# A change to a kernel

A Trainium2 kernel in raw Bass. Each change is traced through the code before it is run; then its result is given, and at the end why.

## The inputs

From the reference program:

~~~python
D_MODEL = 2048
BATCH = 1
SEQ = 256
DEPTH = 1
CHUNK = 64
Q_BLOCK = 128
D_MIX = D_MODEL
M_HEADS = 4
M_DV = D_MIX // 2 // M_HEADS
M_DQK = M_DV // 2
M_QK = 2 * M_HEADS * M_DQK
CONV_W = 4
A_HEADS = 4
A_DV = D_MIX // 2 // A_HEADS
A_DQK = A_DV // 2
D_FF = -(-8 * D_MODEL // (3 * 256)) * 256
RMS_EPS = 1e-6
NEG = -1e30
IN_SIZES = (M_QK, M_HEADS * M_DV, M_HEADS * M_DV, M_HEADS, M_HEADS,
            A_HEADS * 2 * A_DQK, A_HEADS * 2 * A_DQK, A_HEADS * A_DV)
N_IN = sum(IN_SIZES)
kernel_name = 'hymba_mlstm_diffattn_block'
_drawn_inputs = setup_inputs
def setup_inputs(seed: int = 0) -> dict:
    key = jax.random.key(seed)
    ks = jax.random.split(key, 20)
    f32 = jnp.float32
    def nrm(k, shape, scale):
        return jax.random.normal(k, shape, f32) * scale
    return {
        'x': nrm(ks[0], (BATCH, SEQ, D_MODEL), 1.0),
        'norm1_w': 1.0 + nrm(ks[1], (DEPTH, D_MODEL), 0.02),
        'w_in': nrm(ks[2], (DEPTH, D_MODEL, N_IN), D_MODEL ** -0.5),
        'conv_w': nrm(ks[3], (DEPTH, CONV_W, M_QK), CONV_W ** -0.5),
        'conv_b': nrm(ks[4], (DEPTH, M_QK), 0.02),
        'i_bias': nrm(ks[5], (DEPTH, M_HEADS), 0.1),
        'f_bias': jnp.linspace(3.0, 6.0, M_HEADS, dtype=f32)[None, :] + nrm(ks[6], (DEPTH, M_HEADS), 0.1),
        'm_norm_w': 1.0 + nrm(ks[7], (DEPTH, M_HEADS, M_DV), 0.02),
        'q_norm_w': 1.0 + nrm(ks[8], (DEPTH, A_DQK), 0.02),
        'k_norm_w': 1.0 + nrm(ks[9], (DEPTH, A_DQK), 0.02),
        'lambda_q1': nrm(ks[10], (DEPTH, A_DQK), 0.1),
        'lambda_k1': nrm(ks[11], (DEPTH, A_DQK), 0.1),
        'lambda_q2': nrm(ks[12], (DEPTH, A_DQK), 0.1),
        'lambda_k2': nrm(ks[13], (DEPTH, A_DQK), 0.1),
        'a_norm_w': 1.0 + nrm(ks[14], (DEPTH, A_HEADS, A_DV), 0.02),
        'w_out': nrm(ks[15], (DEPTH, D_MIX, D_MODEL), D_MIX ** -0.5),
        'norm2_w': 1.0 + nrm(ks[16], (DEPTH, D_MODEL), 0.02),
        'w_gate': nrm(ks[17], (DEPTH, D_MODEL, D_FF), D_MODEL ** -0.5),
        'w_up': nrm(ks[18], (DEPTH, D_MODEL, D_FF), D_MODEL ** -0.5),
        'w_down': nrm(ks[19], (DEPTH, D_FF, D_MODEL), D_FF ** -0.5),
    }
def setup_inputs(seed=0):
    import zlib
    import numpy as np
    out = dict(_drawn_inputs(seed))
    spreads = {}
    factors = {'conv_b': 8.0,
     'i_bias': 8.0,
     'm_norm_w': 8.0,
     'q_norm_w': 4.743,
     'k_norm_w': 4.469,
     'a_norm_w': 5.546,
     'norm2_w': 4.558}
    for name, (base, spread) in spreads.items():
        noise = np.random.default_rng([zlib.crc32(name.encode()), seed]).standard_normal(out[name].shape)
        drawn = base * np.exp(spread * noise) if base else spread * noise
        out[name] = __import__('jax').numpy.asarray(drawn.astype(out[name].dtype))
    for name, factor in factors.items():
        out[name] = (out[name] * factor).astype(out[name].dtype)
    return out
~~~

## The kernel

This version passes the check below. Parts that the changes do not touch are left out, as marked.

~~~python
import math
from collections import namedtuple
from contextlib import ExitStack
import numpy as np
import concourse.bass as bass
from concourse import mybir
F32 = mybir.dt.float32
F32R = mybir.dt.float32r
ALU = mybir.AluOpType
ACT = mybir.ActivationFunctionType
AX = mybir.AxisListType
P = 128
SEQ = 256
TT = SEQ // P
D = 2048
KT = D // P
D_FF = 5632
KF = D_FF // P
NG = 512
CH = 2 * NG
HEADS = 4
DQK = 128
DV = 256
CONV_W = 4
EPS = 1e-6
NEG = -1e30
LAM_INIT = 0.8 - 0.6 * math.exp(-0.3 * 0)
SCALE = DQK ** -0.5
RAW = 8
SPLIT = 4
WARM = 8
C_MQK, C_MV, C_MO, C_IF = 0, 1024, 2048, 3072
C_AQ, C_AK, C_AV = 3080, 4104, 5128
G_AQ, G_AK, G_AV, G_MQ, G_MK, G_MV, G_MO = 0, 2, 4, 6, 7, 8, 10
IN_COLS = [C_AQ + NG * g for g in range(6)] + [NG * g for g in range(6)]
IF_W = 16
GC = KT // 2
IN_CHUNKS = len(IN_COLS) * GC
OUT0 = IN_CHUNKS
OUT_GROUPS = D // NG
FF0 = OUT0 + OUT_GROUPS * GC
FF_SLICES = D_FF // NG
FF_CHUNKS = 2 * GC
DOWN0 = FF0 + FF_SLICES * FF_CHUNKS
CHUNKS = DOWN0 + 2 * KF
Step = namedtuple("Step", "kind index load part pair")
SLICE_ORDER = "ggggPguPuPuuu"
HALF = SLICE_ORDER.count("g")
N_PAIRS = SLICE_ORDER.count("P")
PAIR_K = (8, 10, 6)
PLAIN_K = [k for k in range(0, KT, 2) if k not in PAIR_K]
FIRST_ORDER = "ggguuPgPgPuuu"
DOWN_PAIRS = ((18, 22, 26, 30, 34), (6, 10, 14, 18, 22, 26, 30, 34))
SUM_BLOCKS = (slice(4, 6), slice(6, 8), slice(3, 9, 5), slice(1, 3))
SUM_AT = (5, 9, 13, 17)
E7, E5, E6, E3 = range(4)
def sum_place(k):
    m = k // 4
    g = next(g for g in range(4) if m in range(*SUM_BLOCKS[g].indices(KF // 4)))
    return g, list(range(*SUM_BLOCKS[g].indices(KF // 4))).index(m)
def plan():
    steps = [Step("one", n, n, 0, 0) for n in range(FF0)]
    load, pair, starts = FF0, 0, []
    def add_pair(index):
        nonlocal load, pair
        for part in range(4):
            steps.append(Step("pair", index, load, part, pair))
        load, pair = load + 2, pair + 1
    for i in range(FF_SLICES):
        starts.append(len(steps))
        count = {"g": 0, "u": 0, "P": 0}
        for kind in SLICE_ORDER if i else FIRST_ORDER:
            if kind == "P":
                add_pair(count["P"])
# ... lines 75 to 78 left out
    for p in range(2):
        starts.append(len(steps))
        k = 0
        while k < KF:
            if k in DOWN_PAIRS[p]:
                add_pair(k)
                k += 2
            else:
                steps.append(Step("one", k, load, 0, 0))
                load, k = load + 1, k + 1
    return steps, starts
PLAN, STARTS = plan()
SLICE_START, DOWN_START = STARTS[:FF_SLICES], STARTS[FF_SLICES:]
STEPS = SLICE_START[2] - SLICE_START[1]
LAST_USE = {st.load + (st.part == 3): n for n, st in enumerate(PLAN) if st.kind != "pair" or st.part >= 2}
PAIR_END = [max(c for c in range(STEPS) if PLAN[n + c].kind in ("pair", "g")) for n in SLICE_START]
EVAC_AT = 20
DOWN_PAIR_END = [max([n for n in range(DOWN_START[p], len(PLAN)) if PLAN[n].kind == "pair"
                      and (p or n < DOWN_START[1])], default=0) for p in range(2)]
R_N1, R_N2, R_MN, R_AN, R_CW, R_CB, R_QN, R_KN, R_LAM = 0, 16, 32, 40, 48, 80, 88, 89, 90
N_PAR = 94
AT_GATES, AT_GATE_TURN, AT_ROWS, AT_COLS = 10, 14, 18, 28
AT_SCORE = [39 + 5 * h for h in range(HEADS)]
AT_PT = [p + 4 for p in AT_SCORE]
AT_PV = [p + 5 for p in AT_SCORE]
AT_Y = [p + 7 for p in AT_SCORE]
AT_CONV = [GC * (G_MQ + 1) + 9, GC * (G_MK + 1) + 7]
AT_SILU = [AT_CONV[0] + 4, AT_CONV[1] + 2]
AT_MS = [73 + 4 * h for h in range(HEADS)]
AT_MPV = [p + 4 for p in AT_MS]
AT_MY = [94, 99]
LAG = 3
def hybrid_block_kernel(nc, x, x_turned, params, gate_bias, gate_w, weights, out):
    ctx = ExitStack()
    with ctx:
        def sb(name, shape, dt=F32, stack=ctx, parts=P):
            return stack.enter_context(nc.sbuf_tensor(name, [parts] + shape, dt))
        def sem(name):
            return ctx.enter_context(nc.semaphore(name))
# ... lines 118 to 123 left out
        stage = sb("stage", [TT, NG])
# ... lines 125 to 202 left out
        av = sb("av", [TT, HEADS * DV], F32, attn)
        attn.close()
        lstm = ExitStack()
        conv = sb("conv", [HEADS, SEQ], F32, lstm)
        mq = sb("mq", [HEADS, SEQ], F32, lstm)
        mk = sb("mk", [HEADS, SEQ], F32, lstm)
        m_num = sb("m_num", [TT, HEADS, DV + 1], F32, lstm)
        lstm.close()
        mix.close()
        ff = ExitStack()
        hid_hi = sb("hid_hi", [KF, SEQ], F32R, ff)
        hid_lo = sb("hid_lo", [KF, SEQ], F32R, ff)
        third_hi = sb("third_hi", [NG], F32R, ff)
        third_lo = sb("third_lo", [NG], F32R, ff)
        sum_hi = hid_hi[:, KF - 4:KF, :].rearrange("p k s -> p (k s)")
        sum_lo = hid_lo[:, KF - 4:KF, :].rearrange("p k s -> p (k s)")
        down_hi = act_hi[:].rearrange("p k s -> p (k s)")
        down_lo = act_lo[:].rearrange("p k s -> p (k s)")
        ff.close()
        acc = [ctx.enter_context(nc.psum_tensor(f"acc{i}", [P, NG], F32)) for i in range(4)]
        aux = [ctx.enter_context(nc.psum_tensor(f"aux{i}", [P, NG], F32)) for i in range(4)]
        e_step = sem("e_step")
        e_summed = sem("e_summed")
        e_hi_done = sem("e_hi_done")
        e_lo_done = sem("e_lo_done")
        t13_ready = sem("t13_ready")
# ... lines 229 to 232 left out
        evac_step = sem("evac_step")
        third_ready = sem("third_ready")
        third_step = sem("third_step")
        third_hi_done = sem("third_hi_done")
        third_lo_done = sem("third_lo_done")
# ... lines 238 to 250 left out
        lo_done = sem("lo_done")
        chunk_used = sem("chunk_used")
# ... lines 253 to 324 left out
        x1_ready = sem("x1_ready")
# ... lines 326 to 339 left out
        neg_rows = nc.dram_tensor("neg_rows", (HEADS, SEQ), F32, kind="Internal").ap()
# ... lines 341 to 346 left out
        def _(sp):
            def load(n, slot):
                sp.dma_start(w_raw[:, slot:slot + 1, :], w_t[:, n, :]).then_inc(raw_landed[slot], 16)
            sp.dma_start(xt[:, xt_parts[0], :], x_turned[:, xt_parts[0], :]).then_inc(xt_landed[0], 16)
            sp.dma_start(w_raw[:, 0:1, 0:NG], w_t[:, 0:1, 0:NG]).then_inc(first_landed, 16)
            sp.dma_start(w_raw[:, 0:1, NG:CH], w_t[:, 0:1, NG:CH]).then_inc(raw_landed[0], 16)
            for n in range(1, 8):
                if n < 5:
# ... lines 355 to 394 left out
        CONSTS = 8
        parts = (slice(0, P), slice(P, P + SEQ))
        def wif_half(j):
            return w_if_parts[:, 0:KT * IF_W].rearrange("p (k c) -> p k c", k=KT)[:, :, 8 * j:8 * j + 8]
        @block.tensor
        def _(pe):
            def chunk(n, slot, banks, kts, width, hi, lo, first, last, by_bank=False, is_first=False):
                pe.wait_ge(*((first_lo, 1) if is_first else (lo_done, n + 1)))
                for j in range(width):
# ... lines 404 to 420 left out
            def turn(src, banks, done):
                for t in range(TT):
                    for b in range(4):
                        mm = pe.transpose(banks[t][:, P * b:P * (b + 1)], src[:, t, P * b:P * (b + 1)], ident[:])
                    mm.then_inc(done, 1)
            def gates():
                pe.wait_ge(wif_lo, 1)
                pe.wait_ge(const_ready, CONSTS)
                pe.wait_ge(x_lo_done, KT)
                for k in range(KT):
                    w = w_if_parts[:, IF_W * k:IF_W * k + P]
                    pe.matmul(aux[2][:, 0:SEQ], w, act_hi[:, k, :], start=(k == 0), stop=False)
                    pe.matmul(aux[2][:, 0:SEQ], w, act_lo[:, k, :], start=False, stop=(k == KT - 1))
                pe.matmul(aux[2][:, 288:290], ones[:], lam_prod, start=True, stop=True).then_inc(gates_summed, 1)
            def turn_gates():
                pe.wait_ge(gate_sums_ready, 1)
                for t in range(TT):
                    mm = pe.transpose(aux[2][:, SEQ + IF_W * t:SEQ + IF_W * (t + 1)],
                                      gate_sums[:, P * t:P * (t + 1)], ident[0:IF_W, 0:IF_W])
                mm.then_inc(gates_done, 1)
            def gate_rows():
                pe.wait_ge(gates_read, 1)
                for j in range(2):
                    for t in range(TT):
                        mm = pe.transpose(aux[3][0:HEADS, SEQ * j + P * t:SEQ * j + P * (t + 1)],
                                          gate_cols[:, t, HEADS * j:HEADS * (j + 1)], ident[:])
                mm.then_inc(rows_turned, 1)
            def gate_columns():
                pe.wait_ge(rows_ready, 1)
                pe.wait_ge(lam_read, 1)
                for j, row in enumerate((a_row, neg_m)):
                    for t in range(TT):
                        o = 8 * j + 4 * t
                        mm = pe.transpose(aux[2][:, o:o + 4], row[:, P * t:P * (t + 1)], ident[0:4, 0:4])
                mm.then_inc(cols_turned, 1)
            def scores(h):
                if h == 0:
                    pe.wait_ge(qk_out, 8)
                else:
                    pe.wait_ge(exped, h)
                for c in range(2):
                    b = 2 * h + c
                    pe.matmul(aux[1][:, P * c:P * (c + 1)], aq[:, b, 0:P], ak[:, b, 0:P], start=True, stop=True)
                    mm = pe.matmul(aux[0][:, SEQ * c:SEQ * (c + 1)], aq[:, b, P:SEQ], ak[:, b, :],
                                   start=True, stop=True)
                mm.then_inc(scored, 1)
            def turn_mat(h):
                pe.wait_ge(mat_ready, h + 1)
                if h:
                    pe.wait_ge(mat_out, h)
                for b in range(3):
                    mm = pe.transpose(aux[2][:, P * b:P * (b + 1)], a_mat[:, P * b:P * (b + 1)], ident[:])
                mm.then_inc(mat_turned, 1)
            def attend(h):
                pe.wait_ge(mat_out, h + 1)
                pe.wait_ge(av_ready, 2 * (h // 2 + 1))
                if h:
                    pe.wait_ge(y_mul, h)
                v = slice(DV * h, DV * (h + 1))
                pe.matmul(aux[3][:, 0:DV], a_turn[:, 0:P], av[:, 0, v], start=True, stop=True)
                pe.matmul(aux[3][:, DV:2 * DV], a_turn[:, P:2 * P], av[:, 0, v], start=True, stop=False)
                pe.matmul(aux[3][:, DV:2 * DV], a_turn[:, 2 * P:3 * P], av[:, 1, v],
                          start=False, stop=True).then_inc(pv_done, 1)
            def turn_y(h):
                pe.wait_ge(y_scaled, h + 1)
                for b in range(2):
                    for t in range(TT):
                        mm = pe.transpose(aux[3][:, SEQ * b + P * t:SEQ * b + P * (t + 1)],
                                          stage[:, t, P * b:P * (b + 1)], ident[:])
                mm.then_inc(y_turned, 1)
            def turn_mqk(j):
                pe.wait_ge(stage_ready, 10 + 2 * j)
                if j == 0:
                    pe.wait_ge(exped, HEADS)
                else:
                    pe.wait_ge(conv_done, j)
                for b in range(HEADS):
                    for t in range(TT):
                        o = SEQ * (b % 2) + P * t
                        mm = pe.transpose(aux[b // 2][:, o:o + P], stage[:, t, P * b:P * (b + 1)], ident[:])
                mm.then_inc(m_turned, 1)
            def lstm_scores(h):
                if h == 0:
                    pe.wait_ge(silu_done, 2)
                else:
                    pe.wait_ge(mw_ready, h)
                pe.matmul(aux[0][:, 0:SEQ], mk[:, h, 0:P], mq[:, h, :], start=True, stop=True)
                pe.matmul(aux[0][:, SEQ:SEQ + P], mk[:, h, P:SEQ], mq[:, h, P:SEQ], start=True,
                          stop=True).then_inc(m_scored, 1)
            def lstm_attend(h):
                pe.wait_ge(mw_ready, h + 1)
                pe.wait_ge(mv_ready, 2 * (h // 2 + 1))
                if h == 0:
                    pe.wait_ge(y_mul, HEADS)
                else:
                    pe.wait_ge(mnum_read, 2 * h)
                    pe.wait_ge(msq_done, h)
                pe.matmul(aux[2][:, 0:DV + 1], m_w[:, 0:P], mv[:, 0, h, :], start=True, stop=True)
                pe.matmul(aux[3][:, 0:DV + 1], m_w[:, P:2 * P], mv[:, 0, h, :], start=True, stop=False)
                pe.matmul(aux[3][:, 0:DV + 1], m_w[:, 2 * P:3 * P], mv[:, 1, h, :], start=False,
                          stop=True).then_inc(mpv_done, 1)
# ... lines 522 to 565 left out
            for n in range(OUT0, FF0):
                g, c = divmod(n - OUT0, GC)
                if c == 0:
                    if g < 2:
                        pe.wait_ge(acc_free, len(IN_COLS) - 1 + g)
                    else:
                        pe.wait_ge(x1_ready, 2 * (g - 1))
                if g == 0 and c == 4:
                    pe.wait_ge(turn_lo, 2)
# ... lines 575 to 579 left out
                if n == AT_MY[1]:
                    pe.wait_ge(stage_ready, 16)
                    pe.wait_ge(turn_lo, 2)
                    turn(stage, aux[0:2], turned)
                if g >= 1 and c == LAG:
                    pe.wait_ge(x1_ready, 2 * g)
                    pe.wait_ge(turn_lo, 2 + 2 * g)
                    turn(res[:, :, NG * (g - 1):NG * g], aux[0:2], turned)
            def three(bank, hi, lo, slot, half, start, stop):
                cols = slice(NG * half, NG * (half + 1))
                pe.matmul(bank[:], hi, w_lo[:, slot, cols], start=start, stop=False)
                pe.matmul(bank[:], lo, w_hi[:, slot, cols], start=False, stop=False)
                return pe.matmul(bank[:], hi, w_hi[:, slot, cols], start=False, stop=stop)
            def tile(k, t):
                tok = slice(P * t, P * (t + 1))
                return act_hi[:, k, tok], act_lo[:, k, tok]
            def summed(e, j):
                if j == 2:
                    return third_hi[:, P * e:P * (e + 1)], third_lo[:, P * e:P * (e + 1)]
                cols = slice(2 * P * e + P * j, 2 * P * e + P * (j + 1))
                return sum_hi[:, cols], sum_lo[:, cols]
            def ff_pair(i, n, j):
                q1, q5, q7, q6 = aux[2], aux[3], aux[0], aux[1]
                k, begin, end = PAIR_K[j], j == 0, j == N_PAIRS - 1
                pe.wait_ge(lo_done, n + 1)
                three(q1, *tile(k, 0), n % SPLIT, 0, begin, end).then_inc(chunk_used, 1)
                pe.wait_ge(lo_done, n + 2)
                three(acc[0], *tile(k + 1, 0), (n + 1) % SPLIT, 0, False, end)
                three(acc[2], *summed(E3, j), (n + 1) % SPLIT, 1, begin and i > 0, False).then_inc(chunk_used, 1)
                pe.wait_ge(lo_done, n + 3)
                if begin and i:
                    pe.wait_ge(hid_lo_done, 2 * i)
                if begin and not i:
                    pe.wait_ge(turn_lo, 12)
                three(q5, *summed(E5, j), (n + 2) % SPLIT, 0, begin, end)
                three(q7, *summed(E7, j), (n + 2) % SPLIT, 1, begin, end).then_inc(chunk_used, 1)
                pe.wait_ge(lo_done, n + 4)
                three(acc[1], *tile(k + 1, 1), (n + 3) % SPLIT, 0, False, end)
                three(q6, *summed(E6, j), (n + 3) % SPLIT, 1, begin, end).then_inc(chunk_used, 1)
            def ff_slice(i):
                for n in range(SLICE_START[i], SLICE_START[i] + STEPS):
                    st = PLAN[n]
                    c = n - SLICE_START[i]
                    if c == 0:
                        pe.wait_ge(*((pre_ready, 2 * i) if i else (x1_ready, 6)))
                    if i == 0 and c == 3:
                        pe.wait_ge(x1_ready, 8)
                        pe.wait_ge(turn_lo, 10)
                        turn(res[:, :, NG * 3:NG * 4], aux[0:2], turned)
                    if i == 0 and c == FIRST_ORDER.index("P"):
                        pe.wait_ge(e_lo_done, 1)
                        pe.wait_ge(third_lo_done, 1)
                    if i == 0 and st.kind in ("g", "u"):
                        pe.wait_ge(turn_lo, 6 + 2 * (PLAIN_K[st.index] // 4))
                    if st.kind == "pair" and st.part == 0:
                        ff_pair(i, n, st.index)
                    if st.kind in ("g", "u"):
                        banks = acc[0:2] if st.kind == "g" else acc[2:4]
                        pe.wait_ge(lo_done, n + 1)
                        for kk in range(2):
                            for t in range(TT):
                                begin = st.index == 0 and kk == 0 and (i == 0 or st.kind == "g" or t == 1)
                                end = st.index == HALF - 1 and kk == 1 and st.kind == "u"
                                mm = three(banks[t], *tile(PLAIN_K[st.index] + kk, t), n % SPLIT, kk, begin, end)
                        mm.then_inc(chunk_used, 1)
                    if i and c == 1:
                        turn_hidden(i)
            def turn_hidden(i):
                pe.wait_ge(hid_ready, i * 2)
                pe.wait_ge(hid_lo_done, i * 2 - 2)
                turn(stage, aux[0:2], hid_turned)
            for i in range(FF_SLICES):
                ff_slice(i)
            def hidden_tile(k, t):
                tok = slice(P * t, P * (t + 1))
                return hid_hi[:, k, tok], hid_lo[:, k, tok]
            def hidden_sum(e, k):
                g, a = sum_place(k)
                o = 8 * P * g + 2 * P * e + P * a
                return down_hi[:, o:o + P], down_lo[:, o:o + P]
            def down_pair(p, n, k):
# ... lines 661 to 672 left out
                three(banks[0], *hidden_tile(k + 1, 0), (n + 1) % SPLIT, 0, False, False)
                three(banks[1], *hidden_sum(E3, k), (n + 1) % SPLIT, 1, False, False).then_inc(chunk_used, 1)
                pe.wait_ge(lo_done, n + 3)
                three(q5, *hidden_sum(E5, k), (n + 2) % SPLIT, 0, begin, end)
# ... lines 677 to 702 left out
        def _(act):
            steps = [0]
            def then(ins):
                steps[0] += 1
                ins.then_inc(act_step, 1)
                act.wait_ge(act_step, steps[0])
            def split_hi(n):
                st = PLAN[n]
                src, cols = st.load + (st.part in (1, 3)), slice(0, NG if st.kind == "pair" and st.part == 0 else CH)
                if st.part == 2:
                    act.wait_ge(t13_ready, st.pair + 1)
                elif st.part == 3:
                    act.wait_ge(t4_ready, st.pair + 1)
                else:
                    act.wait_ge(raw_landed[src % RAW], 16 * (src // RAW + 1))
                if n >= SPLIT:
                    act.wait_ge(chunk_used, n - (SPLIT - 1))
                act.activation(w_hi[:, n % SPLIT, cols], w_raw[:, src % RAW, cols], ACT.Copy).then_inc(hi_done, 1)
            def turned_hi(dst, j, t):
                act.wait_ge(scaled_ready, j)
                act.activation(dst, scaled[:, t, :].rearrange("p (k s) -> p k s", k=4),
                               ACT.Copy).then_inc(turn_hi, 1)
            act.dma_start(par[:], params).then_inc(par_landed, 16)
            def x_hi(b):
                act.wait_ge(xt_landed[b], 16)
                for k in range(xt_parts[b].start, xt_parts[b].stop):
                    act.activation(act_hi[:, k, :], xt[:, k, :], ACT.Copy,
                                   scale=par[:, R_N1 + k:R_N1 + k + 1]).then_inc(x_hi_done, 1)
            def x_squares(b):
                act.wait_ge(x_landed[b], 16)
                for t in range(TT):
                    if b:
                        act.wait_ge(x_squared, 2 * b - 1 + t)
                    act.activation(gated[:, t, :], res[:, t, NG * b:NG * (b + 1)], ACT.Square,
                                   accum_out=ss_x[:, t, b:b + 1]).then_inc(x_squared, 1)
            def small_work(n):
# ... lines 739 to 750 left out
                if n == 9:
                    act.wait_ge(wif_landed, 16)
                    act.activation(wif_half(0), w_if[:], ACT.Copy).then_inc(wif_hi, 1)
                if 1 <= g <= 4 and c == LAG - 1:
                    act.wait_ge(chunk_used, g * GC)
# ... lines 756 to 761 left out
                if 1 <= g <= 4 and c == 2 * LAG:
                    dst, w = (aq, R_QN) if g <= 2 else (ak, R_KN)
                    b = 4 * ((g - 1) % 2)
                    for t in range(TT):
                        act.wait_ge(qk_turned, 2 * g - 1 + t)
                        act.activation(dst[:, b:b + 4, P * t:P * (t + 1)],
                                       aux[t][:].rearrange("p (k s) -> p k s", k=4),
                                       ACT.Copy, scale=par[:, w:w + 1]).then_inc(qk_out, 1)
                if 5 <= g <= 10 and c == LAG - 1:
                    act.wait_ge(chunk_used, g * GC)
                    banks = acc[2 * ((g - 1) % 2):2 * ((g - 1) % 2) + 2]
                    for t in range(TT):
# ... lines 774 to 779 left out
                        else:
                            o = 2 * (g - 1 - G_MV)
                            dst = mv[:, t, o:o + 2, 0:DV]
                            src, done = banks[t][:].rearrange("p (h d) -> p h d", h=2), mv_ready
                        act.activation(dst, src, ACT.Copy, scale=r1[:, t:t + 1]).then_inc(done, 1)
                if n == AT_GATE_TURN + LAG:
                    act.wait_ge(gates_read, 1)
# ... lines 787 to 794 left out
                for h in range(HEADS):
# ... lines 796 to 806 left out
                    if n == AT_PT[h] + 1:
                        act.wait_ge(mat_turned, h + 1)
                        if h:
                            act.wait_ge(pv_done, h)
                        act.activation(a_turn[:], aux[2][:, 0:P + SEQ], ACT.Copy).then_inc(mat_out, 1)
                    if n == AT_PV[h] + 2:
                        act.wait_ge(pv_done, h + 1)
# ... lines 814 to 828 left out
                    if n == AT_Y[h] + LAG:
                        act.wait_ge(y_mul, h + 1)
                        act.activation(y_hi[:, 8 + 2 * h:10 + 2 * h, :],
                                       scaled[:, 0, :].rearrange("p (k s) -> p k s", k=2),
                                       ACT.Copy).then_inc(y_hi_done, 1)
                if g in (G_MQ + 1, G_MK + 1) and c == 2 * LAG:
                    j = g - G_MQ - 1
# ... lines 836 to 878 left out
            def x1_squares(g):
                act.wait_ge(x1_ready, 2 * g + 2)
                for t in range(TT):
                    s = act.activation(gated[:, t, :], res[:, t, NG * g:NG * (g + 1)], ACT.Square,
                                       accum_out=ss_x1[:, t, g:g + 1])
                s.then_inc(x1_squared, 1)
            def x1_hi(g):
                for t in range(TT):
                    turned_hi(act_hi[:, 4 * g:4 * g + 4, P * t:P * (t + 1)], 5 + 2 * g + t, t)
            def hidden_hi(i):
                for t in range(TT):
                    act.wait_ge(hid_turned, i * 2 + (t - 1))
                    act.activation(hid_hi[:, 4 * i - 4:4 * i, P * t:P * (t + 1)],
                                   aux[t][:].rearrange("p (k s) -> p k s", k=4), ACT.Copy).then_inc(hid_hi_done, 1)
            def gate(i):
                if i:
                    act.wait_ge(hid_ready, 2 * i)
                else:
                    act.wait_ge(r2_ready, 1)
                for t in range(TT):
                    act.wait_ge(pre_ready, 2 * i + t + 1)
                    act.activation(gated[:, t, :], scaled[:, t, :], ACT.Silu,
                                   scale=r2[:, t:t + 1]).then_inc(gate_act, 1)
# ... lines 902 to 905 left out
            for k in range(2):
                act.activation(act_hi[:, k, :], xt[:, k, :], ACT.Copy,
                               scale=par[:, R_N1 + k:R_N1 + k + 1]).then_inc(x_hi_done, 1)
                if k == 0:
                    act.wait_ge(first_landed, 16)
                    act.activation(w_hi[:, 0, 0:NG], w_raw[:, 0, 0:NG], ACT.Copy).then_inc(first_hi, 1)
                else:
                    act.wait_ge(raw_landed[0], 16)
                    act.activation(w_hi[:, 0, NG:CH], w_raw[:, 0, NG:CH], ACT.Copy).then_inc(hi_done, 1)
            for n in range(FF0):
                if n:
                    split_hi(n)
                small_work(n)
                if n > OUT0 + GC and (n - OUT0) % GC == LAG - 1:
                    x1_squares((n - OUT0) // GC - 1)
                if n > OUT0 + GC and (n - OUT0) % GC == 2 * LAG:
                    x1_hi((n - OUT0) // GC - 1)
                if n == OUT0 + 2 * GC + 2 * LAG + 1:
                    act.wait_ge(third_ready, 1)
                    act.activation(third_hi[:], stage[:, 0, :], ACT.Copy).then_inc(third_hi_done, 1)
                if n == OUT0 + 3 * GC + 2 * LAG + 1:
                    act.wait_ge(e_summed, 1)
                    act.activation(sum_hi, stage[:].rearrange("p a n -> p (a n)"), ACT.Copy).then_inc(e_hi_done, 1)
            def ff_slice(i):
                for c in range(STEPS):
                    split_hi(SLICE_START[i] + c)
                    if c == 4 and i:
                        hidden_hi(i)
                    if c == LAG - 1 and not i:
                        x1_squares(3)
                    if c == 2 * LAG and not i:
                        x1_hi(3)
                        act.wait_ge(x1_tot, 1)
                        act.activation(root, tot, ACT.Sqrt, bias=eps, scale=1.0 / D).then_inc(x1_root, 1)
                    if c == EVAC_AT:
                        act.wait_ge(chunk_used, SLICE_START[i] + PAIR_END[i] + 1)
                        if i:
                            act.wait_ge(hid_ready, 2 * i)
                        act.activation(gated[:, 1, :], aux[2][:], ACT.Copy).then_inc(q1_copied, 1)
                    if c == STEPS - 1:
                        gate(i)
            for i in range(FF_SLICES):
                ff_slice(i)
            for n in range(DOWN_START[0], len(PLAN)):
# ... lines 950 to 953 left out
                if c - 2 in SUM_AT and DOWN_PAIRS[0]:
# ... lines 955 to 957 left out
                    act.activation(down_hi[:, 8 * P * g:8 * P * (g + 1)], gated[:].rearrange("p a n -> p (a n)"),
                                   ACT.Copy).then_inc(down_e_hi, 1)
                for p in range(2):
                    if DOWN_PAIRS[p] and n == DOWN_PAIR_END[p] + 4:
                        act.wait_ge(chunk_used, DOWN_PAIR_END[p] + 1)
                        act.wait_ge(down_e_lo, len(SUM_AT))
                        if p:
                            act.wait_ge(down_step, 8)
                        act.activation(gated[:, 0, :], (acc[0] if p else acc[2])[:], ACT.Copy).then_inc(down_q1, 1)
        @block.vector
        def _(dve):
            steps = [0]
            def then(*instructions):
                for ins in instructions:
                    steps[0] += 1
                    ins.then_inc(dve_step, 1)
                dve.wait_ge(dve_step, steps[0])
            def split_lo(n):
                st = PLAN[n]
                src, cols = st.load + (st.part in (1, 3)), slice(0, NG if st.kind == "pair" and st.part == 0 else CH)
                dve.wait_ge(hi_done, n + 1)
                dve.tensor_tensor(w_lo[:, n % SPLIT, cols], w_raw[:, src % RAW, cols],
                                  w_hi[:, n % SPLIT, cols].bitcast(F32), ALU.subtract).then_inc(lo_done, 1)
                if st.kind == "pair" and st.part < 2:
                    weight_sums(n, st)
# ... lines 983 to 996 left out
            def weighted(banks, w):
                if counts["turns"]:
                    dve.wait_ge(turn_lo, counts["turns"])
                for t in range(TT):
                    dve.wait_ge(turned, counts["turns"] + t + 1)
                    weights = par[:, w:w + 4].unsqueeze(2).to_broadcast([P, 4, P])
                    dve.tensor_tensor(scaled[:, t, :].rearrange("p (k s) -> p k s", k=4),
                                      banks[t][:].rearrange("p (k s) -> p k s", k=4), weights,
                                      ALU.mult).then_inc(scaled_ready, 1)
            def weighted_lo(hi, lo):
                for t in range(TT):
                    counts["turns"] += 1
                    dve.wait_ge(turn_hi, counts["turns"])
                    tok = slice(P * t, P * (t + 1))
                    dve.tensor_tensor(lo[:, :, tok], scaled[:, t, :].rearrange("p (k s) -> p k s", k=4),
                                      hi[:, :, tok].bitcast(F32), ALU.subtract).then_inc(turn_lo, 1)
            def x_lo(b):
                for k in range(xt_parts[b].start, xt_parts[b].stop):
                    dve.wait_ge(x_hi_done, k + 1)
                    dve.scalar_tensor_tensor(out=act_lo[:, k, :], in0=xt[:, k, :], scalar=par[:, R_N1 + k:R_N1 + k + 1],
                                             in1=act_hi[:, k, :].bitcast(F32), op0=ALU.mult,
                                             op1=ALU.subtract).then_inc(x_lo_done, 1)
# ... lines 1019 to 1209 left out
            def free_group(n):
                g, c = n // GC, n % GC
                if 1 <= g <= len(IN_COLS) and c == LAG + 2:
                    last = {G_AQ: (stage_ready, 2), G_AQ + 1: (stage_ready, 4), G_AK: (stage_ready, 6),
                            G_AK + 1: (stage_ready, 8), G_AV: (av_ready, 2), G_AV + 1: (av_ready, 4),
                            G_MQ: (stage_ready, 10), G_MK: (stage_ready, 12), G_MV: (mv_ready, 2),
                            G_MV + 1: (mv_ready, 4), G_MO: (sig_done, 2), G_MO + 1: (sig_done, 4)}[g - 1]
                    dve.wait_ge(*last)
                    dve.sem_inc(acc_free, 1)
            def x1_group(g):
                dve.wait_ge(chunk_used, OUT0 + (g + 1) * GC)
                for t in range(TT):
                    r = res[:, t, NG * g:NG * (g + 1)]
                    dve.tensor_tensor(r, r, acc[2 * (g % 2) + t][:], ALU.add).then_inc(x1_ready, 1)
            def x1_block(g):
                weighted(aux[0:2], R_N2 + 4 * g)
                weighted_lo(act_hi[:, 4 * g:4 * g + 4, :], act_lo[:, 4 * g:4 * g + 4, :])
            def hidden(i):
                dve.wait_ge(chunk_used, (SLICE_START + DOWN_START)[i])
                dve.wait_ge(gate_act, 2 * i)
                dve.wait_ge(evac_step, 6 * i - 2)
                for t in range(TT):
                    dve.tensor_tensor(stage[:, t, :], acc[2 + t][:], stage[:, t, :], ALU.add).then_inc(evac_step, 1)
                for t in range(TT):
                    dve.wait_ge(evac_step, 6 * i - 1 + t)
                    dve.scalar_tensor_tensor(out=stage[:, t, :], in0=stage[:, t, :], scalar=r2[:, t:t + 1],
                                             in1=gated[:, t, :], op0=ALU.mult, op1=ALU.mult).then_inc(hid_ready, 1)
            def hidden_lo(i):
                for t in range(TT):
                    dve.wait_ge(hid_hi_done, 2 * i + t - 1)
                    ks, tok = slice(4 * i - 4, 4 * i), slice(P * t, P * (t + 1))
                    dve.tensor_tensor(hid_lo[:, ks, tok], aux[t][:].rearrange("p (k s) -> p k s", k=4),
                                      hid_hi[:, ks, tok].bitcast(F32), ALU.subtract).then_inc(hid_lo_done, 1)
            def block_sums(of, e, done, step):
                dve.tensor_tensor(e[E7], of[0][0], of[0][1], ALU.subtract).then_inc(done, 1)
                dve.tensor_tensor(e[E5], of[0][1], of[1][1], ALU.subtract).then_inc(done, 1)
                dve.wait_ge(done, step + 1)
                dve.tensor_tensor(e[E6], e[E7], of[1][1], ALU.add).then_inc(done, 1)
                dve.wait_ge(done, step + 3)
                return dve.tensor_tensor(e[E3], of[1][0], e[E6], ALU.subtract)
            def x1_sums(g):
                turned_x = scaled[:].rearrange("p t (j h s) -> p t j h s", j=2, h=2)
                if g == 1:
                    e = stage[:, 0, :].rearrange("p (e s) -> p e s", e=4)
                    block_sums([[turned_x[:, t, 1, h, :] for t in range(TT)] for h in range(2)],
                               [e[:, m, :] for m in range(4)], third_step, 0).then_inc(third_ready, 1)
                if g == 2:
                    e = stage[:].rearrange("p a (e j s) -> p (a e) j s", e=2, j=2)
                    dve.wait_ge(third_lo_done, 1)
                    block_sums([[turned_x[:, t, :, h, :] for t in range(TT)] for h in range(2)],
                               [e[:, m] for m in range(4)], e_step, 0).then_inc(e_summed, 1)
            for n in range(FF0):
                if n == 0:
                    dve.memset(stage[:, 0, 0:SEQ], 0.0).then_inc(warm_ready, 1)
                    dve.wait_ge(par_landed, 16)
                    for k in range(2):
                        dve.wait_ge(x_hi_done, k + 1)
                        dve.scalar_tensor_tensor(out=act_lo[:, k, :], in0=xt[:, k, :],
                                                 scalar=par[:, R_N1 + k:R_N1 + k + 1],
                                                 in1=act_hi[:, k, :].bitcast(F32), op0=ALU.mult,
                                                 op1=ALU.subtract).then_inc(x_lo_done, 1)
                        half = slice(NG * k, NG * (k + 1))
                        dve.wait_ge(*((first_hi, 1) if k == 0 else (hi_done, 1)))
                        dve.tensor_tensor(w_lo[:, 0, half], w_raw[:, 0, half], w_hi[:, 0, half].bitcast(F32),
                                          ALU.subtract).then_inc(first_lo if k == 0 else lo_done, 1)
                else:
                    split_lo(n)
                small_work(n)
                free_group(n)
                if n > OUT0 + GC and (n - OUT0) % GC == LAG - 1:
                    x1_group((n - OUT0) // GC - 1)
                if n > OUT0 + GC and (n - OUT0) % GC == 2 * LAG:
                    x1_block((n - OUT0) // GC - 1)
                    x1_sums((n - OUT0) // GC - 1)
                if n == OUT0 + 3 * GC - 1:
                    dve.wait_ge(third_hi_done, 1)
                    dve.tensor_tensor(third_lo[:], stage[:, 0, :], third_hi[:].bitcast(F32),
                                      ALU.subtract).then_inc(third_lo_done, 1)
            def ff_slice(i):
                for c in range(STEPS):
                    split_lo(SLICE_START[i] + c)
                    if c == 1 and not i:
                        dve.wait_ge(e_hi_done, 1)
                        dve.tensor_tensor(sum_lo, stage[:].rearrange("p a n -> p (a n)"),
                                          sum_hi.bitcast(F32), ALU.subtract).then_inc(e_lo_done, 1)
                    if c == LAG - 1 and not i:
                        x1_group(3)
                    if c == 2 * LAG and not i:
                        x1_block(3)
                        dve.wait_ge(x1_squared, 4)
                        dve.tensor_reduce(tot, ss_x1, AX.X, ALU.add).then_inc(x1_tot, 1)
                        dve.wait_ge(x1_root, 1)
                        dve.reciprocal(r2, root).then_inc(r2_ready, 1)
                        dve.wait_ge(r2_ready, 1)
                    if c == LAG - 1 and i:
                        hidden(i)
                    if c == 4 and i:
                        hidden_lo(i)
                    if c == EVAC_AT:
                        dve.wait_ge(q1_copied, i + 1)
                        if i:
                            dve.wait_ge(hid_turned, 2 * i)
                        else:
                            dve.wait_ge(e_lo_done, 1)
                        dve.tensor_tensor(stage[:, 1, :], aux[1][:], gated[:, 1, :],
                                          ALU.subtract).then_inc(evac_step, 1)
                        dve.tensor_tensor(scaled[:, 0, :], acc[0][:], gated[:, 1, :], ALU.add).then_inc(pre_ready, 1)
                        dve.wait_ge(evac_step, 6 * i + 1)
                        dve.wait_ge(pre_ready, 2 * i + 1)
                        dve.tensor_tensor(gated[:, 1, :], aux[0][:], stage[:, 1, :],
                                          ALU.subtract).then_inc(evac_step, 1)
                        dve.wait_ge(evac_step, 6 * i + 2)
                        dve.tensor_tensor(scaled[:, 1, :], acc[1][:], gated[:, 1, :], ALU.add).then_inc(pre_ready, 1)
                    if c == EVAC_AT + 1:
                        dve.tensor_tensor(stage[:, 0, :], aux[3][:], stage[:, 1, :], ALU.add).then_inc(evac_step, 1)
                        dve.wait_ge(evac_step, 6 * i + 3)
                        dve.tensor_tensor(stage[:, 1, :], stage[:, 0, :], aux[0][:],
                                          ALU.subtract).then_inc(evac_step, 1)
            for i in range(FF_SLICES):
                ff_slice(i)
            def hidden_full(g):
                if g:
                    dve.wait_ge(down_e_lo, g)
                parts = [h[:].bitcast(F32).rearrange("p (m f) s -> p m (f s)", f=4)[:, SUM_BLOCKS[g], NG:CH]
                         for h in (hid_hi, hid_lo)]
                dve.wait_ge(hid_lo_done, 2 * FF_SLICES - 2)
                dve.tensor_tensor(scaled[:], parts[0], parts[1], ALU.add).then_inc(full_ready, 1)
            def hidden_sums(g):
                of = scaled[:].rearrange("p a (h t s) -> p a h t s", h=2, t=2)
                e = gated[:].rearrange("p b (e a s) -> p (b e) a s", e=2, a=2)
                dve.wait_ge(full_ready, g + 1)
                block_sums([[of[:, :, h, t, :] for t in range(TT)] for h in range(2)], [e[:, m] for m in range(4)],
                           down_e_step, 3 * g).then_inc(down_e_ready, 1)
            def hidden_sums_lo(g):
                dve.wait_ge(down_e_hi, g + 1)
                dve.tensor_tensor(down_lo[:, 8 * P * g:8 * P * (g + 1)], gated[:].rearrange("p a n -> p (a n)"),
                                  down_hi[:, 8 * P * g:8 * P * (g + 1)].bitcast(F32),
                                  ALU.subtract).then_inc(down_e_lo, 1)
            def down_products(p, part):
# ... lines 1349 to 1352 left out
                if part == 0:
                    dve.wait_ge(down_q1, p + 1)
                    dve.tensor_tensor(stage[:, 0, :], q6[:], gated[:, 0, :], ALU.subtract).then_inc(down_step, 1)
                    dve.tensor_tensor(of[0][0], of[0][0], q1[:], ALU.add).then_inc(down_step, 1)
                    dve.wait_ge(down_step, o + 1)
                    dve.tensor_tensor(stage[:, 1, :], q7[:], stage[:, 0, :], ALU.subtract).then_inc(down_step, 1)
                    dve.tensor_tensor(gated[:, 1, :], q5[:], stage[:, 0, :], ALU.add).then_inc(down_step, 1)
                else:
                    dve.wait_ge(down_step, o + 4)
                    dve.tensor_tensor(of[1][0], of[1][0], stage[:, 1, :], ALU.add).then_inc(down_step, 1)
                    dve.tensor_tensor(of[0][1], of[0][1], gated[:, 1, :], ALU.add).then_inc(down_step, 1)
                    dve.tensor_tensor(scaled[:, 0, :], gated[:, 1, :], q7[:], ALU.subtract).then_inc(down_step, 1)
                    dve.wait_ge(down_step, o + 7)
                    dve.tensor_tensor(of[1][1], of[1][1], scaled[:, 0, :], ALU.add).then_inc(down_step, 1)
            def output(p):
                banks = [[acc[0], acc[1], aux[2], aux[3]], [acc[2], acc[3], aux[0], aux[1]]][p]
                for j in range(4):
                    if p:
                        dve.wait_ge(bank_done, j + 1)
                    else:
                        dve.wait_ge(chunk_used, DOWN_START[1])
                    if DOWN_PAIRS[p]:
                        dve.wait_ge(down_step, 8 * (p + 1))
                    col, t = CH * p + NG * (j // 2), j % 2
                    r = res[:, t, col:col + NG]
                    dve.tensor_tensor(r, r, banks[j][:], ALU.add).then_inc(out_ready, 1)
# ... lines 1379 to 1397 left out
            output(1)
def _chunks(w, cols, k0=0):
    groups = [np.roll(w[:, c:c + NG].reshape(GC, 2, P, NG), -(k0 // 2), axis=0) for c in cols]
    return np.stack(groups).transpose(0, 1, 3, 2, 4).reshape(-1, P, CH)
def kernel(**inputs):
# ... lines 1403 to 1407 left out
    ff = [_chunks(a[name], range(0, D_FF, NG)).reshape(FF_SLICES, GC, P, CH) for name in ("w_gate", "w_up")]
    pairs = np.concatenate([f.reshape(FF_SLICES, GC, P, 2, NG) for f in ff], axis=-1).transpose(0, 1, 3, 2, 4)
    slices = []
    for i in range(FF_SLICES):
        count = {"g": 0, "u": 0, "P": 0}
        for kind in SLICE_ORDER if i else FIRST_ORDER:
            j = count[kind]
            if kind == "P":
                slices += [pairs[i, PAIR_K[j] // 2, b] for b in range(2)]
            else:
                slices.append(ff["gu".index(kind)][i, PLAIN_K[j] // 2])
            count[kind] += 1
    down = a["w_down"].reshape(KF, P, 2, CH).transpose(2, 0, 1, 3).reshape(-1, P, CH)
    weights = np.concatenate([_chunks(w_in, IN_COLS), _chunks(a["w_out"], range(0, D, NG), KT // 2),
                              np.stack(slices), down])
    rows = [a[name].reshape(-1, P) for name in ("norm1_w", "norm2_w", "m_norm_w", "a_norm_w", "conv_w", "conv_b",
                                                "q_norm_w", "k_norm_w", "lambda_q1", "lambda_q2", "lambda_k1",
                                                "lambda_k2")]
    data = {
        "x": x,
        "x_turned": x[0].T.reshape(KT, P, SEQ).transpose(1, 0, 2),
        "params": np.concatenate(rows).T,
        "gate_bias": np.stack([a["i_bias"], a["f_bias"]], axis=1),
        "gate_w": w_in[:, C_IF:C_IF + 8].reshape(KT, P, 8).transpose(1, 0, 2),
        "weights": weights,
    }
    nc = bacc.Bacc("TRN2", target_bir_lowering=False, num_devices=1, dynamic_dma_scratch_size=2048)
    arrays, args = {}, []
    for name, v in data.items():
        v = np.ascontiguousarray(v)
        arrays[f"in_{name}"] = v
        args.append(nc.dram_tensor(f"in_{name}", v.shape, mybir.dt.from_np(v.dtype), kind="ExternalInput").ap())
    args.append(nc.dram_tensor("out_0", (1, SEQ, D), F32, kind="ExternalOutput").ap())
    hybrid_block_kernel(nc, *args)
    r = run_bass_kernel_spmd(nc, [arrays], core_ids=[0])
    return r.results[0]["out_0"]
~~~

## The check

Each version is built for the chip and then run in the instruction-level simulator with its race detector on. The run must end, and the outputs must be finite and agree with the reference within bounds. A version can fail by a data race, a semaphore race, a deadlock, NaN or inf, wrong values, a read of memory that it has not written, or a refusal by the build. The simulator fills memory that was never written with NaN and refuses most reads of bytes that still belong to an earlier tile.

## Change 1, to the kernel above

~~~diff
--- before.py
+++ after.py
@@ -44,12 +44,12 @@
 DOWN0 = FF0 + FF_SLICES * FF_CHUNKS
 CHUNKS = DOWN0 + 2 * KF
 Step = namedtuple("Step", "kind index load part pair")
-SLICE_ORDER = "ggggPguPuPuuu"
+SLICE_ORDER = "ggPgPgPuPuuu"
 HALF = SLICE_ORDER.count("g")
 N_PAIRS = SLICE_ORDER.count("P")
-PAIR_K = (8, 10, 6)
+PAIR_K = (8, 10, 4, 6)
 PLAIN_K = [k for k in range(0, KT, 2) if k not in PAIR_K]
-FIRST_ORDER = "ggguuPgPgPuuu"
+FIRST_ORDER = "gguuPPgPgPuu"
 DOWN_PAIRS = ((18, 22, 26, 30, 34), (6, 10, 14, 18, 22, 26, 30, 34))
 SUM_BLOCKS = (slice(4, 6), slice(6, 8), slice(3, 9, 5), slice(1, 3))
 SUM_AT = (5, 9, 13, 17)
@@ -92,7 +92,7 @@
 STEPS = SLICE_START[2] - SLICE_START[1]
 LAST_USE = {st.load + (st.part == 3): n for n, st in enumerate(PLAN) if st.kind != "pair" or st.part >= 2}
 PAIR_END = [max(c for c in range(STEPS) if PLAN[n + c].kind in ("pair", "g")) for n in SLICE_START]
-EVAC_AT = 20
+EVAC_AT = 22
 DOWN_PAIR_END = [max([n for n in range(DOWN_START[p], len(PLAN)) if PLAN[n].kind == "pair"
                       and (p or n < DOWN_START[1])], default=0) for p in range(2)]
 R_N1, R_N2, R_MN, R_AN, R_CW, R_CB, R_QN, R_KN, R_LAM = 0, 16, 32, 40, 48, 80, 88, 89, 90
@@ -212,8 +212,8 @@
         ff = ExitStack()
         hid_hi = sb("hid_hi", [KF, SEQ], F32R, ff)
         hid_lo = sb("hid_lo", [KF, SEQ], F32R, ff)
-        third_hi = sb("third_hi", [NG], F32R, ff)
-        third_lo = sb("third_lo", [NG], F32R, ff)
+        third_hi = sb("third_hi", [CH], F32R, ff)
+        third_lo = sb("third_lo", [CH], F32R, ff)
         sum_hi = hid_hi[:, KF - 4:KF, :].rearrange("p k s -> p (k s)")
         sum_lo = hid_lo[:, KF - 4:KF, :].rearrange("p k s -> p (k s)")
         down_hi = act_hi[:].rearrange("p k s -> p (k s)")
@@ -594,9 +594,9 @@
                 tok = slice(P * t, P * (t + 1))
                 return act_hi[:, k, tok], act_lo[:, k, tok]
             def summed(e, j):
-                if j == 2:
-                    return third_hi[:, P * e:P * (e + 1)], third_lo[:, P * e:P * (e + 1)]
-                cols = slice(2 * P * e + P * j, 2 * P * e + P * (j + 1))
+                cols = slice(2 * P * e + P * (j % 2), 2 * P * e + P * (j % 2 + 1))
+                if j >= 2:
+                    return third_hi[:, cols], third_lo[:, cols]
                 return sum_hi[:, cols], sum_lo[:, cols]
             def ff_pair(i, n, j):
                 q1, q5, q7, q6 = aux[2], aux[3], aux[0], aux[1]
@@ -922,7 +922,7 @@
                     x1_hi((n - OUT0) // GC - 1)
                 if n == OUT0 + 2 * GC + 2 * LAG + 1:
                     act.wait_ge(third_ready, 1)
-                    act.activation(third_hi[:], stage[:, 0, :], ACT.Copy).then_inc(third_hi_done, 1)
+                    act.activation(third_hi[:], stage[:].rearrange("p a n -> p (a n)"), ACT.Copy).then_inc(third_hi_done, 1)
                 if n == OUT0 + 3 * GC + 2 * LAG + 1:
                     act.wait_ge(e_summed, 1)
                     act.activation(sum_hi, stage[:].rearrange("p a n -> p (a n)"), ACT.Copy).then_inc(e_hi_done, 1)
@@ -1249,12 +1249,11 @@
                 return dve.tensor_tensor(e[E3], of[1][0], e[E6], ALU.subtract)
             def x1_sums(g):
                 turned_x = scaled[:].rearrange("p t (j h s) -> p t j h s", j=2, h=2)
+                e = stage[:].rearrange("p a (e j s) -> p (a e) j s", e=2, j=2)
                 if g == 1:
-                    e = stage[:, 0, :].rearrange("p (e s) -> p e s", e=4)
-                    block_sums([[turned_x[:, t, 1, h, :] for t in range(TT)] for h in range(2)],
-                               [e[:, m, :] for m in range(4)], third_step, 0).then_inc(third_ready, 1)
+                    block_sums([[turned_x[:, t, :, h, :] for t in range(TT)] for h in range(2)],
+                               [e[:, m] for m in range(4)], third_step, 0).then_inc(third_ready, 1)
                 if g == 2:
-                    e = stage[:].rearrange("p a (e j s) -> p (a e) j s", e=2, j=2)
                     dve.wait_ge(third_lo_done, 1)
                     block_sums([[turned_x[:, t, :, h, :] for t in range(TT)] for h in range(2)],
                                [e[:, m] for m in range(4)], e_step, 0).then_inc(e_summed, 1)
@@ -1283,7 +1282,7 @@
                     x1_sums((n - OUT0) // GC - 1)
                 if n == OUT0 + 3 * GC - 1:
                     dve.wait_ge(third_hi_done, 1)
-                    dve.tensor_tensor(third_lo[:], stage[:, 0, :], third_hi[:].bitcast(F32),
+                    dve.tensor_tensor(third_lo[:], stage[:].rearrange("p a n -> p (a n)"), third_hi[:].bitcast(F32),
                                       ALU.subtract).then_inc(third_lo_done, 1)
             def ff_slice(i):
                 for c in range(STEPS):
@@ -1431,7 +1430,7 @@
         "gate_w": w_in[:, C_IF:C_IF + 8].reshape(KT, P, 8).transpose(1, 0, 2),
         "weights": weights,
     }
-    nc = bacc.Bacc("TRN2", target_bir_lowering=False, num_devices=1, dynamic_dma_scratch_size=2048)
+    nc = bacc.Bacc("TRN2", target_bir_lowering=False, num_devices=1, dynamic_dma_scratch_size=1024)
     arrays, args = {}, []
     for name, v in data.items():
         v = np.ascontiguousarray(v)
~~~

### Trace

1. Hunks in order.
 - `SLICE_ORDER`, `PAIR_K`, `FIRST_ORDER`: the step plan, `HALF`, `N_PAIRS`, `PLAIN_K`, and the host packing of weights.
 - `EVAC_AT` 20 to 22: where the aux and acc[0:2] banks are evacuated.
 - `third_hi`, `third_lo`: `NG` to `CH` F32R elements, 2048 to 4096 bytes per partition each.
 - `summed`: columns for j = 2, 3 from the third buffers.
 - `third_hi` copy, `x1_sums(1)`, `third_lo` subtract: now all of `stage`, both halves.
 - `dynamic_dma_scratch_size` 2048 to 1024.

2. Plan counts. The new slice string has 4 g, 4 u, 4 P, and so does the first string. `PLAIN_K` becomes 0, 2, 12, 14, four entries, matching `HALF` = 4. Loads per slice are 4 + 4 + 2·4 = 16 = `FF_CHUNKS`. `STEPS` is 8 + 16 = 24 for both strings. The host loop indexes `PAIR_K[j] // 2` and `PLAIN_K[j] // 2` with the same counts, so weights and plan agree. Part of `plan` is left out; its printed `add_pair(count["P"])` gives index 0..3.

3. Positions. Slice i > 0: g 0,1; P 2-5; g 6; P 7-10; g 11; P 12-15; u 16; P 17-20; u 21-23. First slice: g 0,1; u 2,3; P 4-7; P 8-11; g 12; P 13-16; g 17; P 18-21; u 22,23. `PAIR_END` is 20, and 21 for i = 0. At c = 22 ScalarE waits for `SLICE_START[i] + PAIR_END[i] + 1`, that is start+22 for i = 0. Does that deadlock? ScalarE has issued `split_hi` through c = 22 and VectorE `split_lo` through 22 before its `q1_copied` wait, so PE can finish c = 21. `EVAC_AT + 1` = 23 is still inside the loop, and `gate(i)` at 23 finds `pre_ready` raised at 22. No cycle there.

4. Accumulation flags. acc[0:2] start at g index 0 (c = 0). The last g precedes the last pair in both strings, and that pair passes `end` (j = 3) as stop. For i = 0 acc[2] starts at u (c = 2), and the pair passes `begin and i > 0` = False. For i > 0 acc[2] starts in part 1 of pair 0 at c = 3, and u index 0 restarts only t = 1. u ends at index 3 = `HALF - 1`. Each bank gets one start per slice.

5. The first pair moved from c = 4 to c = 2, so can acc[2] be restarted while `hidden(i)` still reads it? `hidden(i)` is on VectorE at c = 2. Its two adds raise `evac_step` to 6i-1 and 6i (5 and 6 for i = 1: four from evacuation, two here), and VectorE waits for both before its products. Only afterwards does it issue `split_lo(start+3)`. PE's write to acc[2] follows `pe.wait_ge(lo_done, n + 2)` with n = start+2, which needs exactly that split. The read is closed.

6. The same move against `turn_hidden(i)` at c = 1. PE waits for `hid_ready` 2i, then turns `stage` into aux[0:2]. Part 0 writes aux[2], read last by ScalarE before `q1_copied`, on which VectorE waited. Part 2 writes aux[3] and aux[0] after `hid_lo_done` 2i. That comes from VectorE c = 4, after `split_lo(start+4)`.
 `split_hi(start+4)` is now part 2 and needs `t13_ready`, whose producer is called from splits at c = 2 and 3 (`weight_sums`, left out). Split hi at start+4 also needs `chunk_used` start+1, already met by c = 0. ScalarE then runs `hidden_hi`, needing `hid_turned`, which PE raises before entering the pair. No cycle appears. aux[1] is first written in part 3, after the same wait.

7. First slice, i = 0. The pair at c = 4 waits for `e_lo_done` (VectorE c = 1) and `third_lo_done`. Part 2 at c = 6 waits for `lo_done` start+7 and `turn_lo` 12. `x1_block(3)` on VectorE at c = 6 follows `split_lo(6)`; its `turned` input comes from PE at c = 3; its `turn_hi` comes from ScalarE after `split_hi(6)`, which needs `chunk_used` start+3. PE reaches that through c = 2 before the c = 3 turn. Satisfied.
 Pair tiles 4..11 need `turn_lo` 8 and 10; PE waited for 10 at c = 3. Plain tiles 12 and 14 wait for 12.
 Adjacent pairs `PP` are new. They occupy four successive loads, which are four distinct slots modulo `RAW` = 8, and eight plan steps. The waits of the loads are left out; `LAST_USE` is recomputed from the plan.

8. Index check of the new sums. `turned_x` splits one group into j, h: tile 4g + 2j + h. For g = 1, j = 0 is tiles 4,5 and j = 1 is tiles 6,7. `PAIR_K[2]` = 4 uses j % 2 = 0, and `PAIR_K[3]` = 6 uses 1. `e[:, m]` lies at flat 256m + 128j in `stage`; `summed` reads `2 * P * e + P * (j % 2)`. They match. Pairs 0 and 1 keep tiles 8 and 10 with `sum_hi`.

9. `stage[:, 1, :]` is newly written at n = 96+16+6 = 118. Is another user still on it? PE's turn of `stage` at n = 99 raised `turned`, which VectorE's next `weighted` consumed before later blocks. `block_sums` waits for `third_step` 3, so all three earlier sums are finished before E3 raises `third_ready`. ScalarE copies at 119, and VectorE subtracts at n = 96+24-1 = 119 after `third_hi_done`. At 126 `x1_sums(2)` waits for `third_lo_done` before overwriting both halves. Ordered throughout, and each 1024-element operand is in SBUF on a legal engine.

10. Overlay. The ff stack starts where `mix` started: `hid_hi` and `hid_lo` take 45056 bytes each, so `third_lo` now covers offsets 94208..98304. Is a live mix tensor there at n = 119? Declarations are left out. The printed `lstm` users (`conv`, `mq`, `mk`, `m_num`) belong to work around n ≤ 99. The out projection's operands remain live to 127, but their place cannot be read off. `sum_hi` at 40960 is also written near 127, so dead space before that end is already relied on.

11. Space in bytes, with depths the code implies: `w_raw` 32768, `w_hi` and `w_lo` 32768, act pair 32768, `res` 16384, `stage`, `gated`, `scaled` 12288: 126976. The new ff is 98304. Sum 225280, plus scratch 1024 is 226304, against 224 KiB = 229376, which the Trainium skill gives as active SBUF per partition. That leaves 3072 bytes for `par` (376), `ident` (512) and small columns, which is plausible; the full list is left out, so the total cannot be closed. The halved scratch returns 1024 bytes. The DMAs printed here issue from SP and ACT, and the skill ties the descriptor ring to the GpSimd path.

12. Evacuation of the widened pairs. VectorE reads acc[0], acc[1] and the aux banks only after `q1_copied`, while PE's remaining u steps use acc[2:4]. The next slice's c = 0 waits for `pre_ready` 2i. Semaphore totals per slice stay at 6 for `evac_step` and 2 for `pre_ready`, so no constant goes stale. More block products add some rounding, but the formula per pair is unchanged.

13. Weighing. No race, cycle or index fault follows from the printed lines. The riskiest new access is the earlier write of acc[2] at c = 3, closed by `pe.wait_ge(lo_done, n + 2)`. The residual risks are the unprinted SBUF layout around the larger third buffers and the left-out weight sums under adjacent pairs. The forecast is a pass.

Verdict before the run: it passes the check (chance of passing: 77 in 100).

### Result

The version failed with a data race.

~~~text
PsumBankConflict: PSUM bank conflict (core 0): PE WRITE(acc2) and the earlier DVE READ(acc2) both use PSUM bank 2, partitions 0-31, and nothing orders them: the earlier instruction is DVE instruction #377 and engine PE is only synchronized with DVE instructions through #376.
Prior Instruction I-9152 : DVE TensorTensor wait:S[chunk_used]>=128 out=[dt.float32@res_set+1536:[[4096, 128], [1, 512]]] in=[dt.float32@res_set+1536:[[4096, 128], [1, 512]], dt.float32@acc2_set:[[512, 128], [1, 512]]] op=AluOpType.add  update:S[x1_ready]++1
Current Instruction I-2897 :  PE Matmult wait:S[lo_done]>=131 out=[dt.float32@acc2_set:[[512, 128], [1, 512]]] in=[dt.float32r@w_lo_set+2048:[[4096, 128], [1, 512]], dt.float32r@act_hi_set:[[4096, 128], [1, 128]]] start_tensor_calc=True stop_tensor_calc=False tile_size=(128, 128) tile_position=(0, 0) 
~~~

## Trying a fix

The message says that PE writes acc2 under `lo_done` >= 131 while DVE instruction #377, waiting for `chunk_used` >= 128, may still read it; PE is ordered only through #376. `FF0` is 96 + 32 = 128, so 131 is n + 1 at c = 2. The DVE add is `x1_group(3)`, which reads acc[2] and acc[3] after `split_lo(130)`, the very split that releases PE. PE waits for `x1_ready` 8 only at c = 3. The old `FIRST_ORDER` had its first u there; "gguuPPgPgPuu" moves it to c = 2 and set off the fault. PE must see `x1_ready` 8 before its first u. Waiting at `FIRST_ORDER.index("u")` keeps the new order; the turn can stay at c = 3, and later first-slice writes are covered.

~~~diff
--- before.py
+++ after.py
@@ -623,4 +623,6 @@
                     if c == 0:
                         pe.wait_ge(*((pre_ready, 2 * i) if i else (x1_ready, 6)))
+                    if i == 0 and c == FIRST_ORDER.index("u"):
+                        pe.wait_ge(x1_ready, 8)
                     if i == 0 and c == 3:
                         pe.wait_ge(x1_ready, 8)
~~~

The eighth `x1_ready` follows both reads of acc[2] and acc[3], so the first u is ordered behind them. `x1_group(3)` needs only `chunk_used` 128 and `split_lo(130)`, whose ScalarE half needs `chunk_used` 127; neither waits for the held PE step, so no cycle arises. No count or space changes. What remains is the left-out weight sums under adjacent pairs and the first run of the later slices and down projection. A pass is likely. Chance of passing: 84 in 100.

The patched version passed the check.

The pass confirms that the added wait orders both `x1_group(3)` reads before the first u, and that the whole change then meets the check; it was not run on a chip. This is a cure. It gives up the overlap of that u step with the two adds and keeps the new order. The `x1_ready` 8 wait left at c = 3 is now redundant. Starting `FIRST_ORDER` with three g would not mend it: `PLAIN_K[2]` is now 12, so PE would wait at c = 2 for `turn_lo` 12, which needs the turn that PE makes only at c = 3, and that is a deadlock.

## Why change 1 failed

The deciding rule is that a TensorE write to a PSUM bank has to be ordered after the bank's last VectorE read. The check enforces it, and the Trainium skill's PSUM page states that such a pair at the same time in one bank and quadrant raises `PSUM_COLLISION` and that colliding reads mostly return wrong data. Before the change, `"ggguuPgPgPuuu"` kept the first u behind the c = 3 wait. Overlapping on a chip (not run) would do harm.

The trace in hindsight. Step 13's "No race, cycle or index fault follows from the printed lines" was false, and steps 4 and 7 left the gap. Step 4 wrote "For i = 0 acc[2] starts at u (c = 2)" but checked only that each bank got one start, not who had last read the bank. Step 5 asked exactly that question for acc[2], but only for `hidden(i)` with i > 0. Step 7 took up the first slice and used the c = 3 wait for `turn_lo` 10, without noting that `pe.wait_ge(x1_ready, 8)` sits in the same branch, one step after the new first u.

The printed code shows it: `if c == LAG - 1 and not i:` calls `x1_group(3)` at c = 2, and on VectorE it follows `split_lo` of that very step. Step 13 instead named the acc[2] write at c = 3, that of the later slices, as the riskiest access and cited `pe.wait_ge(lo_done, n + 2)`. In slice 0 that wait comes only at c = 5, after the first write of acc[2]. The plan positions and flag counts of steps 2 to 4 recount correctly.

To carry over. When a step order is changed and waits are tied to fixed step numbers, find each PSUM bank's new first write, in the first slice separately, and check that the wait for its last reader still comes before it. A `lo_done` wait covers VectorE work only up to that split, not the add issued after it.
